# A change to a kernel

A Trainium2 kernel in raw Bass. Each change is traced through the code before it is run; then its result is given, and at the end why.

## The inputs

From the reference program:

~~~python
D_MODEL = 1024
BATCH = 1
SEQ = 512
DEPTH = 1
DEC_BATCH = 1
DEC_SEQ = 32
PAST_LEN = 512
CHUNK = 64
MIX_WIDTH = D_MODEL
GM_WIDTH = MIX_WIDTH // 2
GM_GROUPS = 4
GM_GROUP_DIM = GM_WIDTH // GM_GROUPS
GM_CHUNK = 128
SB_WIDTH = MIX_WIDTH - GM_WIDTH
SB_HEAD_DIM = 64
SB_HEADS = SB_WIDTH // SB_HEAD_DIM
SB_BLOCK = 128
IN_WIDTH = 2 * GM_WIDTH + 3 * SB_WIDTH
N_EXPERT_GROUPS = 4
EXPERTS_PER_GROUP = 4
N_EXPERTS = N_EXPERT_GROUPS * EXPERTS_PER_GROUP
TOP_K = 2
EXPERT_FF = D_MODEL // 4
EPS = 1e-6
kernel_name = "hybrid_gmlp_stickbreaking_hmoe_stream_step"
_drawn_inputs = setup_inputs
def setup_inputs(seed: int = 0) -> dict:
    key = jax.random.key(seed)
    ks = jax.random.split(key, 24)
    f32 = jnp.float32
    nrm = lambda k, s, sc: jax.random.normal(k, s, f32) * sc
    L = DEPTH
    return {
        "x_prompt": nrm(ks[0], (BATCH, SEQ, D_MODEL), 1.0),
        "x_sample": nrm(ks[1], (DEC_BATCH, DEC_SEQ, D_MODEL), 1.0),
        "cache_sb_k": nrm(ks[2], (L, DEC_BATCH, PAST_LEN, SB_HEADS, SB_HEAD_DIM), 1.0),
        "cache_sb_v": nrm(ks[3], (L, DEC_BATCH, PAST_LEN, SB_HEADS, SB_HEAD_DIM), 1.0),
        "norm1_g": 1.0 + nrm(ks[4], (L, D_MODEL), 0.02),
        "w_in": nrm(ks[5], (L, D_MODEL, IN_WIDTH), D_MODEL ** -0.5),
        "gm_v_norm_g": 1.0 + nrm(ks[6], (L, GM_WIDTH), 0.02),
        "gm_w_s": nrm(ks[7], (L, GM_GROUPS, GM_CHUNK, GM_CHUNK), GM_CHUNK ** -0.5),
        "gm_b_s": nrm(ks[8], (L, GM_GROUPS, GM_CHUNK), 0.02),
        "q_norm_g": 1.0 + nrm(ks[9], (L, SB_HEAD_DIM), 0.02),
        "k_norm_g": 1.0 + nrm(ks[10], (L, SB_HEAD_DIM), 0.02),
        "w_out": nrm(ks[11], (L, MIX_WIDTH, D_MODEL), MIX_WIDTH ** -0.5),
        "norm2_g": 1.0 + nrm(ks[12], (L, D_MODEL), 0.02),
        "w_router_group": nrm(ks[13], (L, D_MODEL, N_EXPERT_GROUPS), D_MODEL ** -0.5),
        "b_router_group": nrm(ks[14], (L, N_EXPERT_GROUPS), 0.01),
        "w_router_expert": nrm(ks[15], (L, N_EXPERT_GROUPS, D_MODEL, EXPERTS_PER_GROUP), D_MODEL ** -0.5),
        "b_router_expert": nrm(ks[16], (L, N_EXPERT_GROUPS, EXPERTS_PER_GROUP), 0.01),
        "w_gate": nrm(ks[17], (L, N_EXPERTS, D_MODEL, EXPERT_FF), D_MODEL ** -0.5),
        "w_up": nrm(ks[18], (L, N_EXPERTS, D_MODEL, EXPERT_FF), D_MODEL ** -0.5),
        "w_down": nrm(ks[19], (L, N_EXPERTS, EXPERT_FF, D_MODEL), EXPERT_FF ** -0.5),
    }
def setup_inputs(seed=0):
    import zlib
    import numpy as np
    out = dict(_drawn_inputs(seed))
    spreads = {}
    factors = {'gm_v_norm_g': 2.771,
     'gm_b_s': 3.438,
     'q_norm_g': 17.598,
     'b_router_group': 4.611,
     'b_router_expert': 4.771,
     'norm2_g': 3.153}
    for name, (base, spread) in spreads.items():
        noise = np.random.default_rng([zlib.crc32(name.encode()), seed]).standard_normal(out[name].shape)
        drawn = base * np.exp(spread * noise) if base else spread * noise
        out[name] = __import__('jax').numpy.asarray(drawn.astype(out[name].dtype))
    for name, factor in factors.items():
        out[name] = (out[name] * factor).astype(out[name].dtype)
    return out
~~~

## The kernel

This version passes the check below. Parts that the changes do not touch are left out, as marked.

~~~python
from contextlib import ExitStack
import concourse.bass as bass
from concourse import mybir
from concourse.alu_op_type import AluOpType as ALU
ACT = mybir.ActivationFunctionType
AX = mybir.AxisListType
F32 = mybir.dt.float32
F32R = mybir.dt.float32r
BF16 = mybir.dt.bfloat16
I32 = mybir.dt.int32
P = 128
EPS = 1e-6
NEG = -1e30
def trunk_step(nc, x_prompt, x_sample, cache_k, cache_v, norm1_g, w_in, gm_v_norm_g, gm_w_s, gm_b_s,
               q_norm_g, k_norm_g, w_out, norm2_g, w_rg, b_rg, w_re, b_re, w_gate, w_up, w_down,
               y_prompt, y_sample, k_prompt, v_prompt, k_sample, v_sample, gv_sample):
    SEQ, D = x_prompt.shape[1], x_prompt.shape[2]
    DEC = x_sample.shape[1]
    HEADS, HD = cache_k.shape[3], cache_k.shape[4]
# ... lines 20 to 22 left out
    KC = D // P
    NT = SEQ // P + 1
    TOK = SEQ + DEC
    rows = [P] * (NT - 1) + [DEC]
    CB = 512
    UK = 4
    UNIT = UK * CB
    BLOCKS = ("gv", "u", "q", "k", "v")
    block_col = {"u": 0, "gv": CB, "q": 2 * CB, "k": 3 * CB, "v": 4 * CB}
    NB = len(BLOCKS)
    U_IN = 2 * NB
    U_ALL = U_IN + 2 * (D // CB)
    NCH = SEQ // P
    KCH = CB // P
    NE = NG + E
    CAP = 96
    ROUNDS = -(-TOK // CAP)
    SLOTS = E * CAP
    NRAW = 12
# ... lines 42 to 45 left out
    y_dram = nc.dram_tensor("expert_rows", [ROUNDS * SLOTS, D], F32, kind="Internal").ap()
    with ExitStack() as ctx:
        def sb(name, shape, dt=F32, stack=ctx):
            return stack.enter_context(nc.sbuf_tensor(name, shape, dt))
        def sem(name):
            return ctx.enter_context(nc.semaphore(name))
        bank = [ctx.enter_context(nc.psum_tensor(f"bank{i}", [P, 512], F32)) for i in range(8)]
        raw = [sb(f"raw{i}", [P, UNIT]) for i in range(3)]
# ... lines 54 to 59 stand in the diff
        maskneg8 = sb("maskneg8", [DEC, HEADS, DEC], BF16)
        negU = sb("negU", [P, P])
        negones = sb("negones", [P, P])
        before = sb("before", [P, P], BF16)
# ... lines 64 to 66 left out
        ssq8 = sb("ssq8", [P, 2 * NT, HEADS])
        rstd8 = sb("rstd8", [P, 2 * NT, HEADS])
# ... lines 69 to 85 left out
        pos_y = [sb(f"pos_y{i}", [P, NT], I32) for i in range(2)]
        cnt = sb("cnt", [P, 1])
        flag = sb("flag", [P, 1], I32)
# ... lines 89 to 96 stand in the diff
        v_sb = sb("v_sb", [P, NT, CB], stack=mix)
        gvn = sb("gvn", [P, NT, CB], stack=mix)
        ckT = sb("ckT", [P, KCH, SEQ], stack=mix)
        cv = sb("cv", [P, NCH, CB], stack=mix)
        ws = ckT[:, :, 0:P]
        st_a = ExitStack()
        xn = [sb(f"xn{i}", [P, D], stack=st_a) for i in range(2)]
        g1b = sb("g1b", [P, D], stack=st_a)
        sqt = [sb(f"sqt{i}", [P, CB], stack=st_a) for i in range(2)]
        gvb = sb("gvb", [P, CB], stack=st_a)
        WmT = sb("WmT", [P, GROUPS, P], stack=st_a)
        qn = [sb(f"qn{i}", [P, CB], stack=st_a) for i in range(2)]
        ut = qn
# ... lines 110 to 120 left out
        x2T = sb("x2T", [P, KC, P], stack=st_c)
        wr_pad = sb("wr_pad", [P, KC, P], stack=st_c)
        rk16 = [sb(f"rk16_{i}", [P, NT, E], stack=st_c) for i in range(2)]
        r4 = [sb(f"r4_{i}", [P, NT, EPG], stack=st_c) for i in range(6)]
        r16 = sb("r16", [P, NT, NG, EPG], stack=st_c)
        sel = [sb(f"sel{i}", [P, NT, NG, EPG], stack=st_c) for i in range(2)]
        st_c.close()
# ... lines 128 to 136 stand in the diff
        xsT_hi = [sb(f"xsT_hi{i}", [P, KC, CAP], F32R) for i in range(2)]
        xsT_lo = [sb(f"xsT_lo{i}", [P, KC, CAP], F32R) for i in range(2)]
        sg = [sb(f"sg{i}", [CAP, FF]) for i in range(2)]
# ... lines 140 to 147 stand in the diff
        ld_qg, ld_kg, ld_wr, ld_br = sem("ld_qg"), sem("ld_kg"), sem("ld_wr"), sem("ld_br")
        ld_ck = [sem(f"ld_ck{i}") for i in range(2)]
        ld_cv, ld_g2 = sem("ld_cv"), sem("ld_g2")
# ... lines 151 to 154 left out
        ssq1_ok, rstd1_ok, xn_ok = sem("ssq1_ok"), sem("rstd1_ok"), sem("xn_ok")
        x_tr, xT_hi_ok, xT_lo_ok = sem("x_tr"), sem("xT_hi_ok"), sem("xT_lo_ok")
        ck_tr, ckT_ok = sem("ck_tr"), sem("ckT_ok")
        hi_ok, lo_ok = sem("hi_ok"), sem("lo_ok")
        half_done, proj_done = sem("half_done"), sem("proj_done")
        acc_free = [sem(f"acc_free{t}") for t in range(NT)]
        gv_gelu, gv_ssq, gv_rstd, gvn_ok = sem("gv_gelu"), sem("gv_ssq"), sem("gv_rstd"), sem("gvn_ok")
        u_gelu, mixed, gm_ok = sem("u_gelu"), sem("mixed"), sem("gm_ok")
        sq_ok, ssq8_ok, rstd8_ok = sem("sq_ok"), sem("ssq8_ok"), sem("rstd8_ok")
        qk_scaled, qk_ok, qk_tr, qkT_ok = sem("qk_scaled"), sem("qk_ok"), sem("qk_tr"), sem("qkT_ok")
        v_ok = sem("v_ok")
        k_out = [sem(f"k_out{i}") for i in range(2)]
        st_out = sem("st_out")
        gm_tr, gmT_hi, gmT_lo = sem("gm_tr"), sem("gmT_hi"), sem("gmT_lo")
        z_ok, az_ok, e_ok, l_ok, sp_ok = sem("z_ok"), sem("az_ok"), sem("e_ok"), sem("l_ok"), sem("sp_ok")
        later_ok = sem("later_ok")
        rest_ok, w_ok, pv_ok, sbT_hi, sbT_lo = sem("rest_ok"), sem("w_ok"), sem("pv_ok"), sem("sbT_hi"), sem("sbT_lo")
# ... lines 172 to 179 left out
        m_hi, m_lo, m_lo_pool, m_used = sem("m_hi"), sem("m_lo"), sem("m_lo_pool"), sem("m_used")
# ... lines 181 to 189 left out
        def tok(t):
            return slice(t * P, t * P + rows[t])
        X_USE, CK_USE = 0, 2 * NT
# ... lines 193 to 198 stand in the diff
            u = use - 2
            if u < 0:
                return
            if u < CK_USE:
                pe.wait_ge(xT_lo_ok, u + 1)
            elif u < QK_USE:
# ... lines 205 to 207 left out
            elif u < PV_USE:
                pe.wait_ge(gmT_lo, u - GM_USE + 1)
# ... lines 210 to 215 left out
        NH = HEADS + 1
        def later_sums(h):
            return later[:, 3 * P * (h % 2):3 * P * (h % 2 + 1)] if h < HEADS else later[:, :]
        def pairs(a, odd, side):
            c = odd * (P + 2 * DEC) + side * DEC
            return a.rearrange("p (w c) -> p w c", c=2 * P)[:, :, c:c + DEC]
        SPLIT_OF = (0, 2, 1)
        def unit_at(i, c, j, a):
            m = 3 * i - 1 + c if isinstance(i, int) else 3 * (3 + a) - 1 + c
            return m % NRAW, (0 if isinstance(i, int) else j) + m // NRAW
# ... lines 226 to 233 left out
        def unit_used(eng, n):
            if n % 2 == 0:
                eng.wait_ge(half_done, n // 2 + 1)
            else:
                eng.wait_ge(proj_done, NT * (n // 2 + 1))
        block = ctx.enter_context(nc.Block())
        @block.sync
        def _(sp_):
            for t in range(NT):
                src = x_prompt[0, tok(t), :] if t < NT - 1 else x_sample[0, :, :]
# ... lines 244 to 251 stand in the diff
                    src, c0, half = w_out, CB * ((n - U_IN) // 2), n % 2
                view = src[0, half * UK * P:(half + 1) * UK * P, c0:c0 + CB].rearrange("(k p) n -> p k n", p=P)
                sp_.dma_start(raw[n % 3][:, :].rearrange("p (k n) -> p k n", k=UK), view).then_inc(ld_raw[n % 3], 16)
# ... lines 255 to 281 stand in the diff
                        sp_.wait_ge(m_lo, n)
                        sp_.sem_inc(sp_tick, 1)
                def gate_up_unit(i, half, m, slot):
                    raw_free(m)
                    load_gate_up(i, half, slot)
                def down_unit(i, m, slot):
                    raw_free(m)
                    load_down(i, slot)
                def first(m):
                    i = (m + 1) // 3
                    if not isinstance(r, int):
                        if m % 3 == 1:
                            sp_.wait_ge(m_lo_pool, (E + 1) * r - 4 + m // 3)
# ... lines 295 to 304 left out
                def few_in_flight(i, b, c):
                    u = 3 * b + c - AHEAD
                    group = i // BODY if isinstance(i, int) else (i - b) // BODY
                    sp_.wait_ge(m_ld[u % NRAW], 32 * (3 * E // NRAW * r + group + 1 + u // NRAW))
                    sp_.sem_inc(sp_tick, 1)
                def step(i, b):
# ... lines 311 to 314 left out
                    sp_.wait_ge(m_lo_pool, (E + 1) * r + i - 3)
                    sp_.sem_inc(sp_tick, 1)
# ... lines 317 to 323 stand in the diff
                        step(BODY * j + b, b)
                for b in range(BODY - 1):
                    step(E - BODY + b, b)
                gate_up_unit(E - 1, 1, 3 * E - 3, NRAW - 3)
                sp_.wait_ge(m_lo_pool, (E + 1) * r + E - 4)
                sp_.sem_inc(sp_tick, 1)
                down_unit(E - 2, 3 * E - 2, NRAW - 2)
                down_unit(E - 1, 3 * E - 1, NRAW - 1)
            moe_loads(0)
            sp_.wait_ge(flag_ok, 1)
# ... lines 334 to 337 left out
            for t in range(NT):
                sp_.wait_ge(y_ok, t + 1)
                dst = y_prompt[0, tok(t), :] if t < NT - 1 else y_sample[0, :, :]
# ... lines 341 to 343 left out
        def _(pool):
# ... lines 345 to 415 left out
            for t in range(NT):
                dst = v_prompt[0, 0, tok(t)] if t < NT - 1 else v_sample[0, 0]
# ... lines 418 to 424 left out
            pool.dma_start(g2b[:, :], norm2_g.broadcast_to([P, D])).then_inc(ld_g2, 16)
            for t in range(NT):
                pool.wait_ge(ssq2_ok, t + 1)
                inv_root(rstd[0:rows[t], 2, t:t + 1], ssq[0:rows[t], 2, t:t + 1], D).then_inc(rstd2_ok, 1)
                pool.wait_ge(xn2_ok, t + 1)
                pool.dma_start(xn_dram[tok(t), :], xn2[t % 2][0:rows[t], :]).then_inc(xn_st[t % 2], 16)
            for i in range(2):
                pool.wait_ge(xn_st[i], 16 * ((NT + 1 - i) // 2))
            def moe_gathers(r):
                s0, u0 = E * r, 3 * E * r
# ... lines 435 to 441 stand in the diff
                def gather(i, p):
                    s = s0 + i
# ... lines 444 to 451 left out
                def lo(i, j, a):
                    m = 3 * i + 1 if not (isinstance(i, int) and i == E) else 3 * E - 1
                    slot = unit_at(i, 2, j, a)[0] if not (isinstance(i, int) and i == E) else (3 * E - 1) % NRAW
# ... lines 455 to 461 stand in the diff
                    pool.wait_ge(y_act, s + 1)
                    pool.wait_ge(y_dve, s + 1)
# ... lines 464 to 509 left out
        def _(act):
# ... lines 511 to 513 left out
            act.dma_start(kg[:, :], k_norm_g.broadcast_to([P, HD])).then_inc(ld_kg, 16)
# ... lines 515 to 520 left out
            act.dma_start(br[:, 0:NG], b_rg.broadcast_to([P, NG])).then_inc(ld_br, 16)
            act.dma_start(br[:, NG:NE], b_re.rearrange("l g e -> l (g e)").broadcast_to([P, E])).then_inc(ld_br, 16)
            def split_hi(n):
                act.wait_ge(ld_raw[n % 3], 16 * (n // 3 + 1))
                if n >= 2:
                    unit_used(act, n - 2)
# ... lines 527 to 533 stand in the diff
                    act.activation(xT_hi[:, 4 * b:4 * b + 4, tok(t)], src, ACT.Copy).then_inc(xT_hi_ok, 1)
            for c2 in range(2):
                act.dma_start(xn[c2][:, :].rearrange("p (c n) -> p c n", c=2),
                              cache_k[0, 0, 2 * c2 * P:2 * (c2 + 1) * P].rearrange("(c p) h d -> p c (h d)", p=P))\
                   .then_inc(ld_ck[c2], 16)
            split_hi(0)
            split_hi(1)
            for b, name in enumerate(BLOCKS):
                if name in ("k", "v"):
                    for t in range(NT):
                        m = NT * (name == "v") + t
                        act.wait_ge(qk_tr, m + 1)
                        src = turn_bank(QK_USE + m)[:, :].rearrange("p (j n) -> p j n", j=KCH)[:, :, 0:rows[t]]
                        if name == "v":
                            act.activation(kT[:, :, tok(t)], src, ACT.Copy).then_inc(qkT_ok, 1)
                        else:
                            if t == 0:
                                act.wait_ge(pc, PC_QPAD)
                            if t < NT - 1:
                                q4 = qpad[:, :, :].rearrange("p (j a) n -> p j a n", a=2)
                                act.activation(q4[0:HD, :, 0, tok(t)], src[0:HD], ACT.Copy)
                                act.activation(q4[HD:P, :, 1, tok(t)], src[HD:P], ACT.Copy).then_inc(qkT_ok, 1)
                            else:
                                for odd in range(2):
                                    act.activation(pairs(qs[0:HD, :], odd, 0), src[0:HD, odd:KCH:2], ACT.Copy)
                                    ins = act.activation(pairs(qs[HD:P, :], odd, 1), src[HD:P, odd:KCH:2], ACT.Copy)
                                ins.then_inc(qkT_ok, 1)
                split_hi(2 * b + 2)
# ... lines 562 to 581 stand in the diff
                        act.activation(ckT[:, :, c * P:(c + 1) * P],
                                       turn_bank(CK_USE + c)[:, :].rearrange("p (j n) -> p j n", j=KCH), ACT.Copy)\
                           .then_inc(ckT_ok, 1)
                split_hi(2 * b + 3)
            def exp_log(h):
# ... lines 587 to 589 left out
                for n, a in enumerate(parts):
                    ins = act.activation(a, a, ACT.Exp, scale=-1.0)
                ins.then_inc(e_ok, 1)
                act.wait_ge(e_ok, h + 1)
                for a in parts:
                    ins = act.activation(a, a, ACT.Ln, bias=1.0)
                ins.then_inc(l_ok, 1)
            def weights(h):
# ... lines 598 to 601 left out
                act.activation(lw[h % 3][:, 512:1024], z[1][:, :], ACT.Exp)
                p = P if h < HEADS else DEC
                act.activation(lw[h % 3][0:p, 1024:ZW], z[2][0:p, 0:256], ACT.Exp).then_inc(w_ok, 1)
# ... lines 605 to 624 stand in the diff
                    exp_log(h + 1)
# ... lines 626 to 637 stand in the diff
            for t in range(NT):
                if t == NT - 1:
                    unit_used(act, U_IN + 3)
                    first_hi(2)
                for b in range(2):
# ... lines 643 to 645 left out
                    src = bank[5 + b][:, :].rearrange("p (k n) -> p k n", k=4)[:, :, 0:rows[t]]
                    act.activation(x2T[:, 4 * b:4 * b + 4, 0:rows[t]], src, ACT.Copy).then_inc(x2T_ok, 1)
# ... lines 648 to 652 left out
            def moe(r):
                s0, u0 = E * r, 3 * E * r
                def hi(m3, at, unit):
                    slot, group = at
# ... lines 657 to 663 stand in the diff
                        act.wait_ge(xs_tr, 2 * s + b + 1)
                        if b == 0 and not (isinstance(i, int) and i < 2):
                            act.wait_ge(m_used, u0 + gate_up_used(i - 2))
                        act.activation(xsT_hi[p][:, 4 * b:4 * b + 4, :].rearrange("p k n -> p (k n)"),
                                       bank[5 + b][:, 0:4 * CAP], ACT.Copy).then_inc(xsT_hi_ok, 1)
                def silu(i, p):
                    s = s0 + i
                    act.wait_ge(m_used, u0 + gate_up_used(i))
                    if not (isinstance(s, int) and s < 2):
                        act.wait_ge(a_tr, s - 1)
                    act.activation(sg[p][:, :], bank[p][0:CAP, 0:FF], ACT.Silu).then_inc(silu_ok, 1)
# ... lines 675 to 681 left out
                def out_rows(i, p, n):
                    act.wait_ge(m_used, u0 + down_used(i))
                    if not (isinstance(r, int) and isinstance(i, int) and i < 2):
                        act.wait_ge(y_st[p], 16 * ((E // 2) * r + n))
                    act.activation(yout[p][:, 0:CB], bank[2][0:CAP, :], ACT.Copy).then_inc(y_act, 1)
                def step(i, j, a):
                    first = isinstance(i, int) and i == 0
                    last = isinstance(i, int) and i == E - 1
                    p = i % 2 if isinstance(i, int) else (3 + a) % 2
                    if not first:
                        hi(1, unit_at(i, 2, j, a), u0 + 3 * i + 1)
# ... lines 693 to 702 stand in the diff
                if not isinstance(r, int):
                    for m in range(3):
                        hi(m, (m, 0), u0 + m)
# ... lines 706 to 721 left out
        def _(dve):
# ... lines 723 to 727 left out
            def split_lo(n):
                dve.wait_ge(hi_ok, n + 1)
                dve.tensor_tensor(wlo[n % 2][:, :], raw[n % 3][:, :], whi[n % 2][:, :].bitcast(F32), ALU.subtract)\
                   .then_inc(lo_ok, 1)
            def square_sum(dst, x, junk):
                return dve.tensor_tensor_reduce(junk, x, x, 1.0, 0.0, ALU.mult, ALU.add, dst)
            def norm_x(t):
                p = rows[t]
                dve.wait_ge(rstd1_ok, t + 1)
                if t == 0:
                    dve.wait_ge(ld_g1, 16)
                dve.scalar_tensor_tensor(out=xn[t % 2][0:p, :], in0=x_sb[0:p, t, :], scalar=rstd[0:p, 0, t:t + 1],
# ... lines 740 to 747 stand in the diff
                if t < NT:
                    dve.wait_ge(ld_x[t], 16)
                    if t >= 2:
                        dve.wait_ge(x_tr, 2 * (t - 1))
                    square_sum(ssq[0:rows[t], 0, t:t + 1], x_sb[0:rows[t], t, :], xn[t % 2][0:rows[t], :]).then_inc(ssq1_ok, 1)
# ... lines 753 to 759 left out
            for b, name in enumerate(BLOCKS):
                split_lo(2 * b + 2)
                for t in range(NT):
# ... lines 763 to 771 left out
                    elif name == "u":
# ... lines 773 to 778 left out
                        for g in range(GROUPS):
                            c = slice(g * P, (g + 1) * P)
                            ins = dve.scalar_tensor_tensor(out=gvn[0:p, t, c], in0=bank[7][0:p, c], scalar=bs_col[0:p, g:g + 1],
                                                           in1=ut[t % 2][0:p, c], op0=ALU.add, op1=ALU.mult)
                        ins.then_inc(gm_ok, 1)
                    elif name in ("q", "k"):
                        m = NT * (b - 2) + t
                        dve.wait_ge(sq_ok, m + 1)
                        dve.tensor_reduce(ssq8[0:p, m, :], sqt[m % 2][0:p, :].rearrange("p (h d) -> p h d", h=HEADS), AX.X,
                                          ALU.add).then_inc(ssq8_ok, 1)
                        dve.wait_ge(rstd8_ok, m + 1)
                        if m >= 2:
# ... lines 791 to 800 stand in the diff
                if h >= 3:
                    dve.wait_ge(pv_ok, h - 2)
                z = z_sets[h % 2]
                p = P if h < HEADS else DEC
                for dst, src in ((lw[h % 3][:, 0:512], z[0][:, :]), (lw[h % 3][:, 512:1024], z[1][:, :]),
                                 (lw[h % 3][0:p, 1024:ZW], z[2][0:p, 0:256])):
                    ins = dve.tensor_scalar(dst.bitcast(I32), src.bitcast(I32), 0x7FFFFFFF, None, ALU.bitwise_and)
                ins.then_inc(az_ok, 1)
            def softplus(h):
# ... lines 810 to 817 left out
                for n, c in enumerate((slice(0, 512), slice(512, 1024), slice(1024, ZW))):
                    p = DEC if h == HEADS and n == 2 else P
                    ins = dve.scalar_tensor_tensor(out=sp[h % 2][0:p, c], in0=z[n][0:p, 0:c.stop - c.start], scalar=0.0,
                                                   in1=lw[h % 3][0:p, c], op0=ALU.max, op1=ALU.add)
                ins.then_inc(sp_ok, 1)
# ... lines 823 to 830 left out
                for k, a, b in adds:
                    ins = dve.tensor_tensor(u[:, k * n:(k + 1) * n], a, b, ALU.add)
                    if k:
# ... lines 834 to 859 stand in the diff
                if h + 1 < NH:
                    abs_z(h + 1)
# ... lines 862 to 864 left out
            sb_lo(NH - 1)
            split_lo(U_IN + 2)
# ... lines 867 to 873 stand in the diff
                p = rows[t]
                dve.wait_ge(rstd2_ok, t + 1)
                if t == 0:
                    dve.wait_ge(ld_g2, 16)
                dve.scalar_tensor_tensor(out=xn2[t % 2][0:p, :], in0=x_sb[0:p, t, :], scalar=rstd[0:p, 2, t:t + 1],
                                         in1=g2b[0:p, :], op0=ALU.mult, op1=ALU.mult).then_inc(xn2_ok, 1)
            def logits(t):
# ... lines 881 to 883 left out
                dve.tensor_tensor(lg[0:rows[t], t, :], bank[7][0:rows[t], 0:NE], br[0:rows[t], :], ALU.add).then_inc(lg_ok, 1)
            for t in range(NT + 2):
# ... lines 886 to 892 stand in the diff
                        dve.wait_ge(xn_st[t % 2], 16 * (t // 2))
                    square_sum(ssq[0:p, 2, t:t + 1], x_sb[0:p, t, :], xn2[t % 2][0:p, :]).then_inc(ssq2_ok, 1)
# ... lines 895 to 963 left out
            for c in range(2):
# ... lines 965 to 971 left out
                link(dve.scalar_tensor_tensor(out=rk[:, :], in0=rd[:, :], scalar=-float(CAP), in1=rank_of[c][:, :], op0=ALU.mult,
                                              op1=ALU.add))
                link(dve.scalar_tensor_tensor(out=rk[:, :], in0=eid[:, :], scalar=float(CAP), in1=rk[:, :], op0=ALU.mult, op1=ALU.add))
                ins = dve.scalar_tensor_tensor(out=pos_y[c][:, :], in0=rd[:, :], scalar=float(SLOTS), in1=rk[:, :], op0=ALU.mult,
                                               op1=ALU.add)
            ins.then_inc(places_ok, 1)
            def moe(r):
# ... lines 979 to 985 stand in the diff
                        dve.wait_ge(xsT_hi_ok, 2 * (s0 + i) + b + 1)
                        dve.tensor_tensor(xsT_lo[p][:, 4 * b:4 * b + 4, :].rearrange("p k n -> p (k n)"), bank[5 + b][:, 0:4 * CAP],
                                          xsT_hi[p][:, 4 * b:4 * b + 4, :].rearrange("p k n -> p (k n)").bitcast(F32),
                                          ALU.subtract).then_inc(xsT_lo_ok, 1)
                def times_up(i, p):
                    dve.wait_ge(silu_ok, s0 + i + 1)
                    dve.tensor_tensor(sg[p][:, :], sg[p][:, :], bank[p][0:CAP, FF:CB], ALU.mult).then_inc(a_ok, 1)
# ... lines 993 to 997 left out
                def out_rows(i, p, n):
                    dve.wait_ge(m_used, u0 + down_used(i))
                    if not (isinstance(r, int) and isinstance(i, int) and i < 2):
                        dve.wait_ge(y_st[p], 16 * ((E // 2) * r + n))
                    dve.tensor_copy(yout[p][:, CB:D], bank[3][0:CAP, :]).then_inc(y_dve, 1)
                def step(i, j, a):
                    first = isinstance(i, int) and i == 0
                    last = isinstance(i, int) and i == E - 1
                    p = i % 2 if isinstance(i, int) else (3 + a) % 2
                    if not first:
                        lo(1, unit_at(i, 2, j, a)[0], u0 + 3 * i + 1, UNIT // 2)
# ... lines 1009 to 1018 stand in the diff
                if not isinstance(r, int):
                    for c in range(2):
                        ins = dve.tensor_scalar(rank_of[c][:, :], rank_of[c][:, :], -float(CAP), None, ALU.add)
                    ins.then_inc(rank_less, 1)
# ... lines 1023 to 1025 left out
                dve.wait_ge(m_lo, u0 + 3)
# ... lines 1027 to 1050 left out
        def _(pe):
# ... lines 1052 to 1056 left out
            def turn4(dst, src, n, done):
                for k in range(4):
                    mm = pe.transpose(dst[:, k * P:k * P + n], src[0:n, k * P:(k + 1) * P], ident[0:n, 0:n])
# ... lines 1060 to 1069 left out
            def project(blk, after):
                for half in range(2):
                    n = 2 * blk + half
                    pe.wait_ge(hi_ok, n + 1)
                    pe.wait_ge(lo_ok, n + 1)
                    for t in range(NT):
                        if blk == 0 and half == 0:
                            pe.wait_ge(xT_lo_ok, 2 * t + 2)
                        if blk >= 1 and half == 0:
                            bank_read(blk - 1, t)
# ... lines 1080 to 1085 stand in the diff
                            mm.then_inc(proj_done, 1)
                        elif t == NT - 1:
                            mm.then_inc(half_done, 1)
                        if after[half]:
                            after[half](t)
            def bank_read(blk, t):
                name = BLOCKS[blk] if blk < NB else "out"
                if name == "gv":
                    pe.wait_ge(gv_gelu, t + 1)
                elif name == "u":
                    pe.wait_ge(acc_free[t], 1)
                elif name in ("q", "k"):
                    pe.wait_ge(qk_scaled, NT * (blk - 2) + t + 1)
# ... lines 1099 to 1350 left out
~~~

## The check

Each version is built for the chip and then run in the instruction-level simulator with its race detector on. The run must end, and the outputs must be finite and agree with the reference within bounds. A version can fail by a data race, a semaphore race, a deadlock, NaN or inf, wrong values, a read of memory that it has not written, or a refusal by the build. The simulator fills memory that was never written with NaN and refuses most reads of bytes that still belong to an earlier tile.

## Change 1, to the kernel above

~~~diff
--- before.py
+++ after.py
@@ -54,6 +54,7 @@
         whi = [sb(f"whi{i}", [P, UNIT], F32R) for i in range(2)]
         wlo = [sb(f"wlo{i}", [P, UNIT], F32R) for i in range(2)]
         x_sb = sb("x_sb", [P, NT, D])
+        xT_s = sb("xT_s", [P, KC, DEC])
         ident = sb("ident", [P, P])
         identb = sb("identb", [P, P], BF16)
         maskneg = sb("maskneg", [P, P], BF16)
@@ -89,8 +90,8 @@
         idx_all = sb("idx_all", [CAP, E], I32)
         idx_cur = [sb(f"idx_cur{i}", [CAP, 1], I32) for i in range(2)]
         mix = ExitStack()
-        xT_hi = sb("xT_hi", [P, KC, TOK], F32R, stack=mix)
-        xT_lo = sb("xT_lo", [P, KC, TOK], F32R, stack=mix)
+        xT_hi = sb("xT_hi", [P, KC, SEQ], F32R, stack=mix)
+        xT_lo = sb("xT_lo", [P, KC, SEQ], F32R, stack=mix)
         qpad = sb("qpad", [P, HEADS, SEQ], stack=mix)
         qs = sb("qs", [P, KCH * P], stack=mix)
         kT = sb("kT", [P, KCH, TOK], stack=mix)
@@ -128,9 +129,7 @@
         mix.close()
         yout = [sb(f"yout{i}", [CAP, D]) for i in range(2)]
         late = [sb(f"raw{i}", [P, UNIT]) for i in range(9, NRAW)]
-        onehot = sb("onehot", [P, 2 * NT, CAP], BF16)
-        sb("gap_d", [P, 2 * KC * TOK - 4 * UNIT - NT * CAP])
-        raw += [sb(f"raw{i}", [P, UNIT]) for i in range(3, 9)] + late
+        eraw = [sb(f"raw{i}", [P, UNIT]) for i in range(3, 9)] + [raw[2], raw[0]] + late + [raw[1]]
         whi.append(sb("whi2", [P, UNIT], F32R))
         wlo.append(sb("wlo2", [P, UNIT], F32R))
         xs = [sb(f"xs{i}", [CAP, D]) for i in range(2)]
@@ -140,8 +139,9 @@
         aT_hi = [sb(f"aT_hi{i}", [P, 2, CAP], F32R) for i in range(2)]
         aT_lo = [sb(f"aT_lo{i}", [P, 2, CAP], F32R) for i in range(2)]
         ids_of = sb("ids_of", [P, 2 * NT, 2 * E], BF16)
+        onehot = sb("onehot", [P, 2 * NT, CAP], BF16)
         idx_rows = sb("idx_rows", [CAP, E])
-        yg = [[raw[2 * c + i][:, 0:D] for i in range(2)] for c in range(2)]
+        yg = [[eraw[2 * c + i][:, 0:D] for i in range(2)] for c in range(2)]
         ld_x = [sem(f"ld_x{t}") for t in range(NT)]
         ld_raw = [sem(f"ld_raw{i}") for i in range(3)]
         ld_g1, ld_ws, ld_gvb, ld_bs = sem("ld_g1"), sem("ld_ws"), sem("ld_gvb"), sem("ld_bs")
@@ -193,6 +193,10 @@
         QK_USE = CK_USE + NCH
         GM_USE = QK_USE + 2 * NT
         PV_USE = GM_USE + NT
+        def block_parts(t):
+            if t < NT - 1:
+                return [(bank[t][:, :], slice(0, CB))]
+            return [(bank[t][j * DEC:(j + 1) * DEC, 0:P], slice(j * P, (j + 1) * P)) for j in range(CB // P)]
         def turn_bank(use):
             return bank[5 + use % 2]
         def wait_turn(pe, use):
@@ -244,8 +248,7 @@
                 sp_.dma_start(x_sb[0:rows[t], t, :], src).then_inc(ld_x[t], 16)
             def load_unit(n):
                 if n >= 3:
-                    sp_.wait_ge(hi_ok, n - 2)
-                    sp_.wait_ge(lo_ok, n - 2)
+                    unit_used(sp_, n - 3)
                 if n < U_IN:
                     src, c0, half = w_in, block_col[BLOCKS[n // 2]], n % 2
                 else:
@@ -255,27 +258,24 @@
             for n in range(U_ALL):
                 load_unit(n)
             def load_gate_up(e, half, slot):
-                dst = raw[slot][:, :].rearrange("p (k n) -> p k n", k=UK)
+                dst = eraw[slot][:, :].rearrange("p (k n) -> p k n", k=UK)
                 for j, w in enumerate((w_gate, w_up)):
                     src = w[0, e, half * UK * P:(half + 1) * UK * P, :].rearrange("(k p) f -> p k f", p=P)
                     sp_.dma_start(dst[:, :, j * FF:(j + 1) * FF], src).then_inc(m_ld[slot], 16)
             def load_down(e, slot):
                 for k in range(2):
-                    sp_.dma_start(raw[slot][:, k * D:(k + 1) * D], w_down[0, e, k * P:(k + 1) * P, :])\
+                    sp_.dma_start(eraw[slot][:, k * D:(k + 1) * D], w_down[0, e, k * P:(k + 1) * P, :])\
                        .then_inc(m_ld[slot], 16)
             def moe_loads(r):
                 u0 = 3 * E * r
                 def raw_free(m):
                     if isinstance(r, int) and isinstance(m, int) and m < NRAW:
-                        if m < 3:
-                            sp_.wait_ge(hi_ok, (U_ALL - 1, U_ALL, U_ALL - 2)[m])
-                            sp_.wait_ge(lo_ok, (U_ALL - 1, U_ALL, U_ALL - 2)[m])
-                        elif m < 9:
+                        if m < 6:
                             sp_.wait_ge(pv_ok, NH)
                             sp_.wait_ge(gmT_lo, NT)
                             sp_.wait_ge(st_out, 16 * (NT + 1))
                         else:
-                            sp_.wait_ge(proj_done, NT * (NB + 2))
+                            unit_used(sp_, U_ALL - 3 + min(m - 6, 2))
                     else:
                         n = u0 + m - (NRAW - 1)
                         sp_.wait_ge(m_hi, n)
@@ -317,7 +317,7 @@
                     down_unit(i - 1, m + 1, 3 * b + 1)
                     few_in_flight(i, b, 2)
                     gate_up_unit(i + 1, 0, m + 2, 3 * b + 2)
-                for m in (2, 0, 3, 4, 5, 6, 1, 7, 8, 9, 10, 11):
+                for m in range(NRAW):
                     first(m)
                 with sp_.Fori(1, E // BODY - 1) as j:
                     for b in range(BODY):
@@ -435,7 +435,7 @@
                 for m in range(3):
                     pool.wait_ge(m_hi, u0 + m + 1)
                     pool.sem_inc(pool_tick, 1)
-                    pool.tensor_tensor(wlo[SPLIT_OF[m]][:, :], raw[m][:, :], whi[SPLIT_OF[m]][:, :].bitcast(F32), ALU.subtract)\
+                    pool.tensor_tensor(wlo[SPLIT_OF[m]][:, :], eraw[m][:, :], whi[SPLIT_OF[m]][:, :].bitcast(F32), ALU.subtract)\
                         .then_inc(m_lo, 1)
                 pool.wait_ge(idx_ok, r + 1)
                 pool.sem_inc(pool_tick, 1)
@@ -455,7 +455,7 @@
                     split = SPLIT_OF[1] if not (isinstance(i, int) and i == E) else SPLIT_OF[2]
                     pool.wait_ge(m_hi, u0 + m + 1)
                     pool.sem_inc(pool_tick, 1)
-                    pool.tensor_tensor(wlo[split][:, D:2 * D], raw[slot][:, D:2 * D], whi[split][:, D:2 * D].bitcast(F32),
+                    pool.tensor_tensor(wlo[split][:, D:2 * D], eraw[slot][:, D:2 * D], whi[split][:, D:2 * D].bitcast(F32),
                                        ALU.subtract).then_inc(m_lo_pool, 1)
                 def store(i, p):
                     s = s0 + i
@@ -527,7 +527,7 @@
                 act.activation(whi[n % 2][:, :], raw[n % 3][:, :], ACT.Copy).then_inc(hi_ok, 1)
             act.wait_ge(ws_tr, 1)
             act.activation(WmT[:, :, :].rearrange("p g s -> p (g s)"), bank[7][:, :], ACT.Copy).then_inc(wmT_ok, 1)
-            for t in range(NT):
+            for t in range(NT - 1):
                 for b in range(2):
                     act.wait_ge(x_tr, 2 * t + b + 1)
                     src = turn_bank(X_USE + 2 * t + b)[:, :].rearrange("p (k n) -> p k n", k=4)[:, :, 0:rows[t]]
@@ -562,20 +562,23 @@
                 for t in range(NT):
                     p = rows[t]
                     act.wait_ge(proj_done, NT * b + t + 1)
-                    a = bank[t][0:p, :]
+                    def evict(dst, func):
+                        for a, c in block_parts(t):
+                            ins = act.activation(dst[0:p, c], a, func)
+                        return ins
                     if name == "gv":
-                        act.activation(gvn[0:p, t, :], a, ACT.Gelu_apprx_tanh).then_inc(gv_gelu, 1)
+                        evict(gvn[:, t, :], ACT.Gelu_apprx_tanh).then_inc(gv_gelu, 1)
                     elif name == "u":
                         if t >= 2:
                             act.wait_ge(gm_ok, t - 1)
-                        act.activation(ut[t % 2][0:p, :], a, ACT.Gelu_apprx_tanh).then_inc(acc_free[t], 1)
+                        evict(ut[t % 2], ACT.Gelu_apprx_tanh).then_inc(acc_free[t], 1)
                     elif name in ("q", "k"):
                         m = NT * (b - 2) + t
                         if m >= 2:
                             act.wait_ge(ssq8_ok, m - 1)
-                        act.activation(sqt[m % 2][0:p, :], a, ACT.Square).then_inc(sq_ok, 1)
+                        evict(sqt[m % 2], ACT.Square).then_inc(sq_ok, 1)
                     else:
-                        act.activation(v_sb[0:p, t, :], a, ACT.Copy).then_inc(v_ok, 1)
+                        evict(v_sb[:, t, :], ACT.Copy).then_inc(v_ok, 1)
                 if b == 0:
                     for c in range(NCH):
                         act.wait_ge(ck_tr, c + 1)
@@ -605,20 +608,13 @@
             def sb_hi(h):
                 act.wait_ge(pv_ok, h + 1)
                 o = turn_bank(PV_USE + h)
-                if h < HEADS:
-                    r0 = HD * (h % 2)
-                    act.activation(xT_hi[r0:r0 + HD, KCH + h // 2, 0:SEQ], o[0:HD, :], ACT.Copy).then_inc(sbT_hi, 1)
-                else:
-                    for odd in range(2):
-                        for a in range(2):
-                            r = slice(HD * a, HD * (a + 1))
-                            ins = act.activation(xT_hi[r, KCH + odd:KC:2, SEQ:TOK], pairs(o[r, :], odd, a), ACT.Copy)
-                    ins.then_inc(sbT_hi, 1)
+                r0 = HD * (h % 2)
+                act.activation(xT_hi[r0:r0 + HD, KCH + h // 2, :], o[0:HD, :], ACT.Copy).then_inc(sbT_hi, 1)
             act.preload_act_table_set("natural_log_exp_and_others")
             exp_log(0)
-            for t in range(NT):
+            for t in range(NT - 1):
                 act.wait_ge(gm_tr, t + 1)
-                src = turn_bank(GM_USE + t)[:, :].rearrange("p (k n) -> p k n", k=KCH)[:, :, 0:rows[t]]
+                src = turn_bank(GM_USE + t)[:, :].rearrange("p (k n) -> p k n", k=KCH)
                 act.activation(xT_hi[:, 0:KCH, tok(t)], src, ACT.Copy).then_inc(gmT_hi, 1)
             for h in range(NH):
                 if h + 1 < NH:
@@ -626,12 +622,11 @@
                 weights(h)
                 if h >= 1:
                     sb_hi(h - 1)
-            sb_hi(NH - 1)
             split_hi(U_IN + 2)
             split_hi(U_IN + 3)
             def first_hi(m):
                 act.wait_ge(m_ld[m], 32)
-                act.activation(whi[SPLIT_OF[m]][:, :], raw[m][:, :], ACT.Copy).then_inc(m_hi, 1)
+                act.activation(whi[SPLIT_OF[m]][:, :], eraw[m][:, :], ACT.Copy).then_inc(m_hi, 1)
             unit_used(act, U_IN + 2)
             first_hi(0)
             first_hi(1)
@@ -657,7 +652,7 @@
                     act.wait_ge(m_ld[slot], 32 * (3 * E // NRAW * r + group + 1))
                     if not (isinstance(unit, int) and unit < 3):
                         act.wait_ge(m_used, unit - 2)
-                    act.activation(whi[SPLIT_OF[m3]][:, :], raw[slot][:, :], ACT.Copy).then_inc(m_hi, 1)
+                    act.activation(whi[SPLIT_OF[m3]][:, :], eraw[slot][:, :], ACT.Copy).then_inc(m_hi, 1)
                 def tokens_hi(i, p):
                     s = s0 + i
                     for b in range(2):
@@ -693,10 +688,12 @@
                         act_hi(i - 1, 1 - p)
                     if not first:
                         hi(2, unit_at(i, 3, j, a), u0 + 3 * i + 2)
+                    if first:
+                        hi(0, unit_at(i, 4, j, a), u0 + 3)
                     if not last:
                         tokens_hi(i + 1, 1 - p)
                     silu(i, p)
-                    if not last:
+                    if not first and not last:
                         hi(0, unit_at(i, 4, j, a), u0 + 3 * i + 3)
                     if not first:
                         out_rows(i - 1, 1 - p, half_of(i - 1, j, 2 + a))
@@ -740,8 +737,12 @@
                                          in1=g1b[0:p, :], op0=ALU.mult, op1=ALU.mult).then_inc(xn_ok, 1)
             def x_lo(t):
                 for b in range(2):
+                    src = turn_bank(X_USE + 2 * t + b)[:, :].rearrange("p (k n) -> p k n", k=4)[:, :, 0:rows[t]]
+                    if t == NT - 1:
+                        dve.wait_ge(x_tr, 2 * t + b + 1)
+                        dve.tensor_copy(xT_s[:, 4 * b:4 * b + 4, :], src).then_inc(xT_lo_ok, 1)
+                        continue
                     dve.wait_ge(xT_hi_ok, 2 * t + b + 1)
-                    src = turn_bank(X_USE + 2 * t + b)[:, :].rearrange("p (k n) -> p k n", k=4)[:, :, 0:rows[t]]
                     dve.tensor_tensor(xT_lo[:, 4 * b:4 * b + 4, tok(t)], src,
                                       xT_hi[:, 4 * b:4 * b + 4, tok(t)].bitcast(F32), ALU.subtract).then_inc(xT_lo_ok, 1)
             for t in range(NT + 1):
@@ -791,10 +792,12 @@
                             dve.wait_ge(qk_tr, m - 1)
                         if m >= NT + 2:
                             dve.wait_ge(k_out[m % 2], 16 * sum(x % 2 == m % 2 for x in range(NT, m)))
-                        rb = rstd8[0:p, m, :].rearrange("p (h a) -> p h a", a=1).broadcast_to([p, HEADS, HD])
-                        dve.tensor_tensor(qn[m % 2][0:p, :].rearrange("p (h d) -> p h d", h=HEADS),
-                                          bank[t][0:p, :].rearrange("p (h d) -> p h d", h=HEADS), rb, ALU.mult)\
-                           .then_inc(qk_scaled, 1)
+                        for a, c in block_parts(t):
+                            n = (c.stop - c.start) // HD
+                            rb = rstd8[0:p, m, c.start // HD:c.stop // HD].rearrange("p (h a) -> p h a", a=1).broadcast_to([p, n, HD])
+                            ins = dve.tensor_tensor(qn[m % 2][0:p, c].rearrange("p (h d) -> p h d", h=n),
+                                                    a.rearrange("p (h d) -> p h d", h=n), rb, ALU.mult)
+                        ins.then_inc(qk_scaled, 1)
                 split_lo(2 * b + 3)
             def abs_z(h):
                 dve.wait_ge(z_ok, h + 1)
@@ -834,26 +837,30 @@
                         link(ins)
                 ins.then_inc(later_ok, 1)
             def sb_lo(h):
-                dve.wait_ge(sbT_hi, h + 1)
                 o = turn_bank(PV_USE + h)
                 if h < HEADS:
+                    dve.wait_ge(sbT_hi, h + 1)
                     r0 = HD * (h % 2)
                     dve.tensor_tensor(xT_lo[r0:r0 + HD, KCH + h // 2, 0:SEQ], o[0:HD, :],
                                       xT_hi[r0:r0 + HD, KCH + h // 2, 0:SEQ].bitcast(F32), ALU.subtract).then_inc(sbT_lo, 1)
                 else:
+                    dve.wait_ge(pv_ok, h + 1)
                     for odd in range(2):
                         for a in range(2):
                             r = slice(HD * a, HD * (a + 1))
-                            ins = dve.tensor_tensor(xT_lo[r, KCH + odd:KC:2, SEQ:TOK], pairs(o[r, :], odd, a),
-                                                    xT_hi[r, KCH + odd:KC:2, SEQ:TOK].bitcast(F32), ALU.subtract)
+                            ins = dve.tensor_copy(xT_s[r, KCH + odd:KC:2, :], pairs(o[r, :], odd, a))
                     ins.then_inc(sbT_lo, 1)
             for i in range(2):
                 dve.wait_ge(k_out[i], K_STORED[i])
             abs_z(0)
             softplus(0)
             for t in range(NT):
+                src = turn_bank(GM_USE + t)[:, :].rearrange("p (k n) -> p k n", k=KCH)[:, :, 0:rows[t]]
+                if t == NT - 1:
+                    dve.wait_ge(gm_tr, t + 1)
+                    dve.tensor_copy(xT_s[:, 0:KCH, :], src).then_inc(gmT_lo, 1)
+                    continue
                 dve.wait_ge(gmT_hi, t + 1)
-                src = turn_bank(GM_USE + t)[:, :].rearrange("p (k n) -> p k n", k=KCH)[:, :, 0:rows[t]]
                 dve.tensor_tensor(xT_lo[:, 0:KCH, tok(t)], src, xT_hi[:, 0:KCH, tok(t)].bitcast(F32), ALU.subtract)\
                    .then_inc(gmT_lo, 1)
             for h in range(NH):
@@ -867,7 +874,9 @@
             for t in range(NT):
                 p = rows[t]
                 dve.wait_ge(proj_done, NT * NB + t + 1)
-                dve.tensor_tensor(x_sb[0:p, t, 0:CB], x_sb[0:p, t, 0:CB], bank[t][0:p, :], ALU.add).then_inc(acc_free[t], 1)
+                for a, c in block_parts(t):
+                    ins = dve.tensor_tensor(x_sb[0:p, t, c], x_sb[0:p, t, c], a, ALU.add)
+                ins.then_inc(acc_free[t], 1)
             split_lo(U_IN + 3)
             link(dve.memset(lg[:, :, :], 0.0))
             def norm_h(t):
@@ -886,7 +895,10 @@
                 if t < NT:
                     p = rows[t]
                     dve.wait_ge(proj_done, NT * (NB + 1) + t + 1)
-                    dve.tensor_tensor(x_sb[0:p, t, CB:D], x_sb[0:p, t, CB:D], bank[t][0:p, :], ALU.add).then_inc(acc_free[t], 1)
+                    for a, c in block_parts(t):
+                        cd = slice(CB + c.start, CB + c.stop)
+                        ins = dve.tensor_tensor(x_sb[0:p, t, cd], x_sb[0:p, t, cd], a, ALU.add)
+                    ins.then_inc(acc_free[t], 1)
                     dve.wait_ge(acc_free[t], 3)
                     if t >= 2:
                         dve.wait_ge(x2_tr, 2 * (t - 1))
@@ -979,7 +991,7 @@
                 s0, u0 = E * r, 3 * E * r
                 def lo(m3, slot, unit, n=UNIT):
                     dve.wait_ge(m_hi, unit + 1)
-                    dve.tensor_tensor(wlo[SPLIT_OF[m3]][:, 0:n], raw[slot][:, 0:n], whi[SPLIT_OF[m3]][:, 0:n].bitcast(F32),
+                    dve.tensor_tensor(wlo[SPLIT_OF[m3]][:, 0:n], eraw[slot][:, 0:n], whi[SPLIT_OF[m3]][:, 0:n].bitcast(F32),
                                       ALU.subtract).then_inc(m_lo, 1)
                 def tokens_lo(i, p):
                     for b in range(2):
@@ -1009,10 +1021,12 @@
                         act_lo(i - 1, 1 - p)
                     if not first:
                         lo(2, unit_at(i, 3, j, a)[0], u0 + 3 * i + 2, UNIT // 2 if last else UNIT)
+                    if first:
+                        lo(0, unit_at(i, 4, j, a)[0], u0 + 3)
                     if not last:
                         tokens_lo(i + 1, 1 - p)
                     times_up(i, p)
-                    if not last:
+                    if not first and not last:
                         lo(0, unit_at(i, 4, j, a)[0], u0 + 3 * i + 3)
                     if not first:
                         out_rows(i - 1, 1 - p, half_of(i - 1, j, 2 + a))
@@ -1080,6 +1094,12 @@
                         for k in range(UK):
                             c = slice(k * CB, (k + 1) * CB)
                             kk = UK * half + k
+                            if t == NT - 1:
+                                for j in range(CB // P):
+                                    mm = pe.matmul(bank[t][j * DEC:(j + 1) * DEC, 0:P], xT_s[:, kk, :],
+                                                   raw[n % 3][:, c.start + j * P:c.start + (j + 1) * P],
+                                                   start=(kk == 0), stop=(kk == KC - 1))
+                                continue
                             mm = three_passes(bank[t][0:rows[t], :], xT_hi[:, kk, tok(t)], xT_lo[:, kk, tok(t)],
                                               whi[n % 2][:, c], wlo[n % 2][:, c], kk == 0, kk == KC - 1)
                         if half == 1:
~~~

### Trace

**1. The diff, hunk by hunk.**
- New fp32 `xT_s` [128, 8, 32].
- `xT_hi` and `xT_lo` shrink from 544 to 512 columns.
- `gap_d` is dropped and `onehot` moves behind `ids_of`. The twelve expert slots become `eraw`: raw3..8, raw2, raw0, raw9..11, raw1. `yg` uses eraw 0..3.
- `block_parts(t)`: for t = 4, bank 4 is read as four 32-partition by 128-column pieces.
- `load_unit` waits `unit_used(n-3)`. `raw_free` has new waits, and first loads go 0..11.
- Pool, ACT and DVE splits read `eraw`.
- ACT no longer writes the sample columns. `sb_hi(NH-1)` is removed.
- DVE copies the sample turns into `xT_s`.
- For expert 0, `hi(0)` and `lo(0)` move ahead of the expert 1 tokens.
- PE computes tile 4 with plain fp32 matmuls from `xT_s` and `raw[n % 3]`.

**2. Layout over `mix`.** New `xT_hi` + `xT_lo` = 2·8·512·4 = 32768 B. After `mix.close()`, `yout` takes 8192 B and `late` 24576 B, which is 32768 exactly. So raw3 starts at the byte where `qpad` starts. In the old layout 34816 B was filled by 32768 + 1920 (`onehot`) + 128 (`gap_d`), also exact. raw3..8 cover 32768..81920: `qpad`, `qs`, `kT`, `v_sb`, `gvn` and the head of `ckT`. No `xT` byte is in them, so loading them during the output projection is possible.

**3. Space.** Counted from the start of `mix`: raw3..8 end at 81920, `whi2`/`wlo2` at 98304, `xs` at 106496, `xsT_*` at 118784, `sg` at 120832, `aT_*` at 123904, `ids_of` at 124544, `onehot` at 126464, `idx_rows` at 126528. The tail's absolute end grows by 1024 + 1920 − 2048 = 896 B. Everything visible ahead of `mix` is 57344 (raw, whi, wlo) + 20480 + 1024 + 2816 (ident to before) + 640 (ssq8, rstd8) = 82304, giving 208832 against about 208 KiB. About 4 KiB is left for the small tensors of the omitted lines. The attention tensors that also set a peak are omitted, and their start moves down by 1024 B. The total cannot be formed; nothing shown exceeds it.

**4. Does `onehot` land on live bytes?** The printed `st_c` tensors x2T through sel take about 10 KiB; with `xn2` and `g2b` at 12 KiB the stack would end near 119328, below `ids_of` at 123904. `onehot` lies above `ids_of`. Attention tensors there are finished once the output projections have run. The `st_c` opening is omitted, so this rests on the printed sizes.

**5. Slot release.** U_ALL = 14, NT = 5. For m = 6, `unit_used(11)` is proj_done ≥ 30, and 11 % 3 = 2 is raw2 = eraw[6]. For m = 7, `unit_used(12)` is half_done ≥ 7, and that is raw0 = eraw[7]. For m = 8..11, `unit_used(13)` is proj_done ≥ 35: this covers raw1 (slot 11) and the last read of `xT_*` under raw9..11. Seven blocks of five increments give 35. For m < 6 the waits pv_ok, gmT_lo, st_out cover the overlaid tensors. The mapping is right.

**6. Streaming loads.** PE now reads `raw[n % 3]` directly, so hi_ok/lo_ok would no longer free it. `load_unit(3)` waits half_done ≥ 1, and PE reaches that increment after hi_ok, lo_ok and tile 4's matmuls, so all three readers are covered. Is there a cycle? Load 12 waits proj_done 25, load 13 half_done 6. `split_hi(12)` waits `unit_used(10)`, i.e. half_done 6, which needs unit 10 only, already split. No cycle. The first PE read of raw[0] follows hi_ok 1, which ACT posts after ld_raw[0] = 16.

**7. The new matmuls.** Stationary `xT_s[:, kk, :]` is [128, 32], moving [128, 128], both fp32; output is bank 4 partitions 32j..32j+31. The Trainium skill's tensor engine page allows output starts at 0/32/64/96 as column tiles, and the row tile is 0 for all. kk = 0 starts four groups in one bank. Do the starts clear one another? The skill's PSUM page states that the cleared region is bank × quadrant written, and each j is its own quadrant, so they do not. Half 1 has kk = 4..7 without start and accumulates. Column tiles may share a bank, and matmuls complete in order, so the increment on j = 3, kk = 7 speaks for all. `mm` is bound before `then_inc`, since `continue` leaves only the k iteration.

**8. Readers of bank 4.** gv, u, q/k, v and both output adds use `block_parts(4)`: columns j·128.. come from partitions 32j.., matching the raw column offset j·P. For q/k, n = 2 heads per piece and rstd8 columns 2j..2j+1 are correct. Is a PSUM input at partition 96 with an SBUF input at 0 illegal? The two-SBUF-input condition does not apply, as only one input is SBUF. All outputs start at partition 0. Increments sit on the last piece, and those engine queues are FIFO. `bank_read` still waits on the same semaphores before reuse.

**9. `xT_s` writers.** x_lo(4) waits x_tr 9 and 10, and copies into chunks 0..3 and 4..7. xT_lo_ok reaches 10, which PE awaits as 2t+2 for t = 4. Later overwrites: chunks 0..3 after gm_tr 5, chunks 4..7 after pv_ok 9. DVE has passed z_ok 1 in `abs_z(0)` before the first one. If z for head 0 were issued inside the v projection, chunk reads might remain; that PE code is omitted. PV for head 8 certainly follows all w_in blocks. `pairs` gives [64, 2, 32], matching `xT_s[r, KCH + odd:KC:2, :]`.

**10. Removed increments.** xT_hi_ok ends at 8, gmT_hi at 4, sbT_hi at 8. The printed waiters reach 2·3+2 = 8, 4, and HEADS = 8. Printed turn waits use xT_lo_ok and gmT_lo, which keep full counts. The last `sb_hi` call in the loop is h−1 = 7. Waits for PV turns are omitted; `sbT_lo` still reaches 9.

**11. Expert step 0.** ACT `hi(0)` for unit u0+3 uses slot 3, waits m_used ≥ u0+1, and writes whi[0]. Its predecessor is unit u0. Does that close a cycle with the expert 1 tokens? Unit u0 needs expert 0's tokens and the three initial splits, not expert 1's copies. DVE `lo(0)` waits m_hi ≥ u0+4, posted by exactly that ACT instruction, ahead of xsT_hi for expert 1. m_hi and m_lo keep unit order. First loads in order 0..11 put slot 3 before any load that waits proj_done 30. No cycle appears.

**12. Leftover names.** Pool, ACT and DVE expert splits and both load helpers all use `eraw`; unit splits keep `raw[n % 3]`. `yg` keeps slot numbers 0..3.

**13. Weighing.** No fault is established. The riskiest new access is PE's direct read of `raw[n % 3]`, closed by `unit_used(sp_, n - 3)`. The overlay under raw9..11 is closed by `unit_used(sp_, U_ALL - 3 + min(m - 6, 2))`. What remains is space in omitted lines, the builder's view of a column tile at 96, and the omitted PE waits. fp32 products for the sample rows are not less exact than the three-pass split. The forecast is a pass.

Verdict before the run: it passes the check (chance of passing: 77 in 100).

### Result

The version failed with a data race.

~~~text
RaceCondition: Single-core race (core 0)
WRITE(xn0) without proper synchronization with prior op WRITE(xn0) which is DVE instruction #21, but this WRITE is only synchronized with DVE instructions through #20. The current op is SDMA packets on HWDGE queue of Activation (qActDynamicHW) engines 0,1,2,3,4,5,6,7,8,9,10,11,12,13,14,15 (#13 on engine 0).
Prior Instruction I-3092 : DVE TensorScalarPtr wait:S[rstd1_ok]>=5 out=[dt.float32@xn0_set:[[1024, 32], [1, 1024]]] in=[dt.float32@x_sb_set+4096:[[5120, 32], [1, 1024]], dt.float32@rstd_set+4:[[15, 32], [1, 1]], dt.float32@g1b_set:[[1024, 32], [1, 1024]]] op0=AluOpType.mult reverse0=False op1=AluOpType.mult reverse1=False apply_transpose=False is_tensor_scalar_addr=False is_scalar_tensor_tensor=True is_tensor_tensor_scan=False negate_second_output=False  update:S[xn_ok]++1
Current Instruction I-2003 : ACT DMACopy out=[dt.float32@xn0_set:[[1024, 128], [512, 2], [1, 512]]] in=[dt.float32@in_cache_sb_k_dram_set:[[512, 128], [65536, 2], [1, 512]]] queue=qActDynamicHW mode=Copy oob_is_err=True cce_op=AluOpType.bypass single_packet=False ant_dge_precooked=True  update:S[ld_ck0]+=16
~~~

## Trying a fix

The message sets the `cache_k` load into `xn0` (`ld_ck0`) against DVE #21. That op's wait `rstd1_ok` >= 5 and offset 4096 in `x_sb` make it `norm_x(4)`, which writes `xn[4 % 2]`; the load is ordered only through DVE #20. ACT's copy loop used to run t = 0..4, so its last wait was `x_tr` >= 10: both turns of tile 4 had been read from `xn[0]`. The changed `for t in range(NT - 1):` ends at `x_tr` >= 8, which covers tile 3 only; DVE now waits for 9 and 10, ACT does not. The load can also overtake the PE's reads of `xn[0]`. A repair must order the loads after `x_tr` = `2 * NT`. Waiting on ACT directly before them does so without restoring the copies. The printed waits dropped with `gm_tr` 5 and `pv_ok` 9 guard no such reuse on ACT.

~~~diff
--- before.py
+++ after.py
@@ -533,4 +533,5 @@
                     src = turn_bank(X_USE + 2 * t + b)[:, :].rearrange("p (k n) -> p k n", k=4)[:, :, 0:rows[t]]
                     act.activation(xT_hi[:, 4 * b:4 * b + 4, tok(t)], src, ACT.Copy).then_inc(xT_hi_ok, 1)
+            act.wait_ge(x_tr, 2 * NT)
             for c2 in range(2):
                 act.dma_start(xn[c2][:, :].rearrange("p (c n) -> p c n", c=2),
~~~

The tenth `x_tr` follows the PE's last reads of `xn[0]`, which likely follow `xn_ok` 5, so both accesses come before the load. No cycle is added: the last two turns need at most `xT_lo_ok` 8, and ACT has already posted the eight `xT_hi_ok` behind it. Space and counts stay as they are. The first race may have hidden a later fault, in the early expert loads, the matmuls at partition 96 or the omitted PE waits; the printed code shows none. Chance of passing: 80 in 100.

The patched version passed the check.

The run confirms that `act.wait_ge(x_tr, 2 * NT)` closes the race, and the check found no second fault; the patched version was not run on a chip. Only the load into `xn[0]` needed the new order, not both loads: the reads of `xn[1]` for tile 3 were already covered by `x_tr` >= 8. The patch cures the fault and keeps all of the change. One cost is that the `xn[1]` load also waits for tile 4's turns, as it did before the change. That the tile 4 reads follow `xn_ok` 5 was a guess at left-out PE lines, marked as likely.

## Why change 1 failed

The rule comes from the message and the code: a buffer's reuse must be ordered after its last writer and its last readers. Before the change nothing printed beside the DMA guarded `xn`; the order was a side effect of a copy loop that served `xT_hi`. A chip has the same hazard, since its engines synchronise only through semaphores: the DMA can overwrite tile 4 before PE reads it, or `norm_x(4)` can overwrite cached keys.

The trace in hindsight. Step 10 stopped short. It listed "Removed increments" and matched them to their waiters, but never listed the waits that left ACT with the dropped trip at t = 4. Step 9 counted x_tr 9 and 10 for DVE only, and no step visited the cache DMA, the next printed statement after the loop.

Step 13's "No fault is established" falls with this.

Step 4's end "near 119328" is an estimate: the printed `mix` tensors end at 96768, the named `st_c` tensors sum to 10272 B, and 12288 B are taken for `xn2` and `g2b`, but the opening of `st_c` and the declarations of `xn2` and `g2b` are not printed. The sums of steps 2 and 3 and the release values of step 5 recount correctly, but step 3's "Everything visible" leaves out `pos_y`, `cnt`, `flag`, `idx_all` and `idx_cur`, which are printed and take 120 B per partition. The trace named no second fault, and the patched version showed none.

To carry over. When a loop trip is dropped from an engine, or moves to another engine, list the waits that the first engine loses with it, and check each later instruction on that queue, DMAs that reuse a staging buffer above all, for a dependence on those waits.
